# A change to a kernel

A Trainium2 kernel in Tile. Each change is traced through the code before it is run; then its result is given, and at the end why.

## The inputs

From the reference program:

~~~python
D_MODEL = 1024
BATCH = 1
SEQ = 512
DEPTH = 1
DEC_BATCH = 8
DEC_SEQ = 8
PAST_LEN = 2048
PAGE_SIZE = 128
D_CONV = D_MODEL
CONV_WIDTH = 3
HEAD_DIM = 64
N_HEADS = D_MODEL // HEAD_DIM
N_KV_HEADS = 4
GROUP = N_HEADS // N_KV_HEADS
WINDOW = 128
BLOCK = WINDOW
D_FF = 2816
Q_WIDTH = N_HEADS * HEAD_DIM
KV_WIDTH = N_KV_HEADS * HEAD_DIM
IN_WIDTH = 3 * D_CONV + Q_WIDTH + 2 * KV_WIDTH + 2 * D_MODEL
RMS_EPS = 1e-6
NEG_INF = -1e30
kernel_name = 'hybrid_conv_swa_sink_convffn_adaln_step'
_drawn_inputs = setup_inputs
def setup_inputs(seed: int = 0) -> dict:
    key = jax.random.key(seed)
    ks = jax.random.split(key, 24)
    f32 = jnp.float32
    def nrm(k, shape, scale=1.0):
        return jax.random.normal(k, shape, f32) * scale
    buf_len = min(WINDOW, PAST_LEN)
    return {
        'x_prompt': nrm(ks[0], (BATCH, SEQ, D_MODEL)),
        'x_sample': nrm(ks[1], (DEC_BATCH, DEC_SEQ, D_MODEL)),
        'c_prompt': nrm(ks[2], (BATCH, D_MODEL)),
        'c_sample': nrm(ks[3], (DEC_BATCH, D_MODEL)),
        'state_conv': nrm(ks[4], (DEPTH, DEC_BATCH, CONV_WIDTH - 1, D_CONV)),
        'cache_k_win': nrm(ks[5], (DEPTH, DEC_BATCH, buf_len, N_KV_HEADS, HEAD_DIM)),
        'cache_v_win': nrm(ks[6], (DEPTH, DEC_BATCH, buf_len, N_KV_HEADS, HEAD_DIM)),
        'state_ffn_conv': nrm(ks[7], (DEPTH, DEC_BATCH, CONV_WIDTH - 1, D_FF)),
        'norm1_g': 1.0 + nrm(ks[8], (DEPTH, D_MODEL), 0.01),
        'norm2_g': 1.0 + nrm(ks[9], (DEPTH, D_MODEL), 0.01),
        'w_ada': nrm(ks[10], (DEPTH, D_MODEL, 6 * D_MODEL), 0.3 * D_MODEL ** -0.5),
        'b_ada': nrm(ks[11], (DEPTH, 6 * D_MODEL), 0.01),
        'w_in': nrm(ks[12], (DEPTH, D_MODEL, IN_WIDTH), D_MODEL ** -0.5),
        'conv_w': nrm(ks[13], (DEPTH, CONV_WIDTH, D_CONV), CONV_WIDTH ** -0.5),
        'w_conv_out': nrm(ks[14], (DEPTH, D_CONV, D_MODEL), D_CONV ** -0.5),
        'attn_sinks': nrm(ks[15], (DEPTH, N_HEADS)),
        'w_attn_out': nrm(ks[16], (DEPTH, Q_WIDTH, D_MODEL), Q_WIDTH ** -0.5),
        'w_mix_out': nrm(ks[17], (DEPTH, D_MODEL, D_MODEL), D_MODEL ** -0.5),
        'w_up': nrm(ks[18], (DEPTH, D_MODEL, 2 * D_FF), D_MODEL ** -0.5),
        'ffn_conv_w': nrm(ks[19], (DEPTH, CONV_WIDTH, D_FF), CONV_WIDTH ** -0.5),
        'w_down': nrm(ks[20], (DEPTH, D_FF, D_MODEL), D_FF ** -0.5),
        'final_g': 1.0 + nrm(ks[21], (D_MODEL,), 0.01),
    }
def setup_inputs(seed=0):
    import zlib
    import numpy as np
    out = dict(_drawn_inputs(seed))
    spreads = {}
    factors = {'norm1_g': 11.233,
     'norm2_g': 180.612,
     'b_ada': 2.934,
     'attn_sinks': 200.0,
     'final_g': 160.653,
     'state_conv': 8.0,
     'state_ffn_conv': 5.763,
     'w_attn_out': 6.271}
    for name, (base, spread) in spreads.items():
        noise = np.random.default_rng([zlib.crc32(name.encode()), seed]).standard_normal(out[name].shape)
        drawn = base * np.exp(spread * noise) if base else spread * noise
        out[name] = __import__('jax').numpy.asarray(drawn.astype(out[name].dtype))
    for name, factor in factors.items():
        out[name] = (out[name] * factor).astype(out[name].dtype)
    return out
~~~

## The kernel

This version passes the check below. Parts that the changes do not touch are left out, as marked.

~~~python
from contextlib import ExitStack
import numpy as np
import concourse.bass as bass
import concourse.tile as tile
from concourse import mybir
from concourse._compat import with_exitstack
from concourse.masks import make_identity
F32 = mybir.dt.float32
F32R = mybir.dt.float32r
AF = mybir.ActivationFunctionType
ALU = mybir.AluOpType
AX = mybir.AxisListType
P = 128
# ... lines 14 to 18 left out
GRP = [(0, 256), (256, 576)]
# ... lines 20 to 44 left out
    row = np.arange(P)
# ... lines 46 to 51 left out
        at = CNS + q * 2 * P
# ... lines 53 to 61 left out
def step_kernel(ctx: ExitStack, tc: tile.TileContext, ins: dict, outs: list):
    nc = tc.nc
    PSUM = bass.MemoryType.PSUM
# ... lines 65 to 80 left out
    def aux():
        return pa.tile([P, 512], F32, tag="aux", name=nm("aux"))
# ... lines 83 to 130 left out
    def split_w_moved(raw):
# ... lines 132 to 135 left out
        pool.dma_start(lo.bitcast(F32), raw, accum_op=ALU.add)
# ... lines 137 to 155 left out
    def kstep(dst, w, xs, k, groups=(0, 1)):
# ... lines 157 to 159 left out
        for wt, x, st, sp_ in ((hi(k), xh, first, False), (hi(k), xl, False, False), (lo(k), xh, False, last)):
            for g in groups:
                matmul(dst[g], wt, x[:, GRP[g][0] : GRP[g][1]], start=st, stop=sp_)
# ... lines 163 to 170 left out
    def product_g(w, xs, g, bank=None, between=None):
        a = aux() if bank is None else bank
        dst = a[:, : GRP[g][1] - GRP[g][0]]
        for k in range(len(xs)):
            kstep({g: dst}, w, xs, k, (g,))
            if between is not None and k == between[0]:
                between[1]()
        return dst
    class PairOperands:
# ... lines 180 to 183 left out
        def sums(self):
            if not self.r:
                self.r = slot("r0"), slot("r1")
                for r, (hi, lo) in zip(self.r, self.x):
                    dve.tensor_tensor(out=r, in0=hi.bitcast(F32), in1=lo.bitcast(F32), op=ALU.add)
# ... lines 189 to 192 left out
            dve.tensor_tensor(out=t[:, b], in0=r1[:, b], in1=t[:, a], op=ALU.add)
# ... lines 194 to 222 left out
    class BesideOperands:
        def __init__(self, x0, x1, r0, r1, made):
            self.x, self.r, self.made = (x0, x1), (r0, r1), made
        def sums(self):
# ... lines 227 to 229 left out
            dve.tensor_tensor(out=t[:, b], in0=r1[:, b], in1=t[:, a], op=ALU.add)
# ... lines 231 to 250 left out
    class RawOperands:
# ... lines 252 to 258 left out
        def sums(self):
# ... lines 260 to 263 left out
            dve.tensor_tensor(out=t[:, b], in0=r1[:, b], in1=t[:, a], op=ALU.add)
# ... lines 265 to 298 left out
    def pair_weights(ra, rb, moved=""):
        c0, c1 = slice(0, 4), slice(4, 8)
        w = {}
        def add(out, x, y):
            dve.tensor_tensor(out=out, in0=x, in1=y, op=ALU.add)
# ... lines 304 to 308 left out
        def low(name, src):
            hi, lo = w[name]
            if name in moved:
                act.activation(lo, hi.bitcast(F32), AF.Copy, scale=-1.0)
                pool.dma_start(lo.bitcast(F32), src, accum_op=ALU.add)
# ... lines 314 to 317 left out
        def sums1():
            w["raw"] = slot("s3", shape=[P, 4, P])
            add(w["raw"], ra[:, c0], rb[:, c0])
            add(rb[:, c0], rb[:, c0], rb[:, c1])
        def sums2():
            add(ra[:, c0], ra[:, c0], rb[:, c0])
            add(ra[:, c1], ra[:, c1], ra[:, c0])
# ... lines 325 to 339 left out
    def pair_product(w, x, steps, out_a0, out_a1, out_b0, out_b1):
        X, Z = (aux()[:, :HT] for _ in range(2))
        Y = halves(mmps())[1][:, :HT]
        p5 = slot("p5")[:, :HT]
        def part(bank, wn, xn_, more=True):
            (hi, lo), xs = w[wn], x[xn_]
            for k in range(4):
                xh, xl = xs[k]
                passes = (hi(k), xh), (hi(k), xl), (lo(k), xh)
                for n, (wt, xx) in enumerate(passes):
                    matmul(
                        bank, wt, xx, start=not more and k + n == 0, stop=k + n == 5,
                        skip_group_check=more,
# ... lines 353 to 356 left out
        parts = [
# ... lines 358 to 362 left out
            (Z, "s4", "x11", lambda: out_a1(Z, p5, ALU.add)),
# ... lines 364 to 367 left out
        for at, (bank, wn, xn_, after) in enumerate(parts):
# ... lines 369 to 375 left out
    def load(dst, src):
        return tc.keep_in_program_order(nc.sync.dma_start(dst, src))
# ... lines 378 to 441 left out
    xTt = [wp.tile([P, 4, NT], F32, tag="oh", name=nm("xT"), bufs=2) for _ in range(2)]
    xT = [xTt[k // 4][:, k % 4, :] for k in range(NK)]
    def rows_rsqrt(out, src, n=P):
        dve.tensor_scalar(
            out=out, in0=src, scalar1=1.0 / D, scalar2=EPS, op0=ALU.mult, op1=ALU.add
# ... lines 447 to 455 left out
    def turn_in(i, hh):
        n = P if i < 4 else 64
        a = aux()
# ... lines 459 to 468 left out
    def turn_c():
        a = aux()
# ... lines 471 to 473 left out
        a = aux()
        transpose(a[:, :88], par, ident[:88, :88])
        dve.tensor_copy(out=parT, in_=a[:, :88])
    def factors(i0, i1):
        r = rs[:, i0:i1]
        dve.tensor_tensor(out=r, in0=part[:, 0, i0:i1], in1=part[:, 1, i0:i1], op=ALU.add)
        rows_rsqrt(r, r)
    def spread(dst, r, rows):
        matmul(
            dst, r.to_broadcast([P, P]), ident[:, rows[0] : rows[1]], start=True, stop=True
        )
    def spread_group(r, g, rows=(64, P)):
        a = aux()
# ... lines 487 to 493 left out
    def affine(out, sc_blk, g_col, n):
        dve.scalar_tensor_tensor(
# ... lines 496 to 499 left out
            op0=ALU.add,
            op1=ALU.mult,
# ... lines 502 to 504 left out
    def ada1_step(j):
        if j not in ada1_ps:
            ada1_ps[j] = aux()
# ... lines 508 to 514 left out
        row = slot("row", shape=[P, 256])
        act.copy(row, ada1_ps[j][:, :256])
        return row
    def ada1_turn(j, row):
        a = aux()
# ... lines 520 to 525 left out
        dve.tensor_tensor(
            out=out, in0=src[:, 0], in1=bias.unsqueeze(3).to_broadcast([P, 2, 2, 9]), op=ALU.add
        )
        dve.tensor_tensor(out=out, in0=out, in1=src[:, 1], op=ALU.add)
        affine(A1[:, k, :], 8 + 2 * j, 48 + 2 * j, 2)
    def normed(k):
        xn.append(slot("xn"))
        dve.tensor_tensor(out=xn[k], in0=xT[k], in1=R, op=ALU.mult)
    def h_parts(k):
# ... lines 535 to 537 left out
        pool.tensor_tensor(out=d, in0=d, in1=bc(A[:, 1:9]), op=ALU.mult)
        pool.tensor_tensor(out=d, in0=d, in1=bc(B[:, 1:9]), op=ALU.add)
        act.activation(pv(hi), pv(t), AF.Identity, scale=A[:, 0:1], bias=B[:, 0:1])
        done = act.activation(sv(hi), sv(t), AF.Copy).ins
        dve.tensor_scalar(
            out=pv(t), in0=pv(t), scalar1=A[:, 0:1], scalar2=B[:, 0:1], op0=ALU.mult, op1=ALU.add
# ... lines 544 to 560 left out
    wk_parts = [
        [wp.tile([P, NK, P], F32R, tag=tag, name=nm(tag), bufs=S_BUFS) for tag in ("whi", "wlo")]
        for _ in range(3)
# ... lines 564 to 574 left out
    def keep_warm(bank, n):
        for _ in range(n):
# ... lines 577 to 591 left out
    warm = aux()
    normed(0)
    normed(1)
    row = ada1_step(0)
# ... lines 596 to 605 left out
    kps = [halves(mmps()) for _ in range(2)]
# ... lines 607 to 612 left out
    kps.append([aux()[:, :256], aux()[:, :320]])
    row = ada1_step(1)
# ... lines 615 to 626 left out
        row = ada1_step(c)
# ... lines 628 to 668 left out
    V = [slot("V", shape=[P, 2, 256]) for _ in range(3)]
# ... lines 670 to 672 left out
        at = i * P if i < 4 else NT - P
        return t[:, at : at + P]
    for i in range(5):
        ps = aux()
# ... lines 677 to 687 left out
    for i in (3, 4):
        a = aux()
# ... lines 690 to 697 left out
    HALF = (slice(0, 64), slice(64, 128))
    KS, QS, ready = {}, {}, {}
    qS = slot("qS", shape=[P, 2, 2, 4, 2, 2, 8])
    qX = slot("qX", shape=[P, 2, 2, 4, 2, 8])
    def key_parts(hd):
        mine, other = HALF[hd % 2], HALF[1 - hd % 2]
        kh, kl = slot("kh", F32R, [P, 512]), slot("kl", F32R, [P, 512])
        split(kh[mine], kl[mine], pv(kT[hd // 2])[mine])
        for x in (kh, kl):
            nc.gpsimd.dma_start(x[other].bitcast(F32), x[mine].bitcast(F32))
        KS[hd] = kh, kl
    def queries(t, ps=None):
# ... lines 710 to 713 left out
        hd, g2 = t // 2, t % 2
        qq = [slot("q", F32R, [P, 512]) for _ in range(2)]
        for par in range(2):
            nc.scalar.activation(qq[par][HALF[par]], pv(ps)[HALF[par]], AF.Copy, scale=scale)
        for par in range(2):
            q, mine, other = qq[par], HALF[par], HALF[1 - par]
            nc.vector.scalar_tensor_tensor(
                out=low[mine], in0=pv(ps)[mine], scalar=scale, in1=q[mine].bitcast(F32),
                op0=ALU.mult, op1=ALU.subtract,
            )
            nc.gpsimd.dma_start(q[other].bitcast(F32), low[mine].bitcast(F32))
            QS[4 * hd + 2 * g2 + par] = q
            ready[hd] = ticks[0] + Q_TICKS
            dst = qS[:, hd // 2, :, :, par, g2, :] if par == hd % 2 else qX[:, hd // 2, :, :, g2, :]
            nc.vector.tensor_scalar(
                out=dst[mine], in0=sv(ps)[mine].rearrange("p (q b t) -> p q b t", q=2, b=4),
                scalar1=scale, scalar2=None, op0=ALU.mult,
            )
        if g2 == 1:
            par = 1 - hd % 2
            for q in range(2):
                nc.gpsimd.dma_start(
                    qS[HALF[1 - par], hd // 2, q, :, par, :, :].rearrange("p b g t -> p b (g t)"),
                    qX[HALF[par], hd // 2, q].rearrange("p b g t -> p b (g t)"),
# ... lines 738 to 747 left out
    nd = con[:, 0:256]
# ... lines 749 to 754 left out
    nc.vector.tensor_scalar(out=nsnk, in0=snk, scalar1=-1.0, scalar2=None, op0=ALU.mult)
    snks = cp.tile([P, 4], F32, tag="snks", name="snks")
    sel = cp.tile([P, 4, 4], F32, tag="sel", name="sel")
    nc.vector.tensor_tensor(
# ... lines 759 to 761 left out
        op=ALU.mult,
# ... lines 763 to 765 left out
    nc.vector.tensor_scalar(out=nsnks, in0=snks, scalar1=-1.0, scalar2=None, op0=ALU.mult)
    par2 = cp.tile([74, P], F32, tag="par2", name="par2")
    for dst, src in (
        (par2[:66], ins["ffn_conv_w"].rearrange("o a (r c) -> (o a r) c", c=P)),
        (par2[66:], ins["final_g"].rearrange("(r c) -> r c", c=P)),
    ):
        with tc.issue_after(h_ready[0]):
            tc.keep_in_program_order(nc.gpsimd.dma_start(dst, src))
    par2T = cp.tile([P, 74], F32, tag="par2T", name="par2T")
    def state_in(parts, nm_, n):
        t = cp.tile([P, n, 16], F32, tag=nm_, name=nm_)
        ps = aux()
# ... lines 778 to 783 left out
    ot = [wp.tile([P, 4, NT], F32, tag="oh", name=nm("o"), bufs=2) for _ in range(2)]
    def softmax(s, n, sinks, nsinks, w):
# ... lines 786 to 798 left out
        nc.vector.tensor_tensor(out=es, in0=sinks, in1=nmx, op=ALU.add)
        nc.scalar.activation(es, es, AF.Exp)
        nc.vector.tensor_tensor(out=den, in0=den, in1=es, op=ALU.add)
        nc.vector.reciprocal(out=den, in_=den)
        for x in range(n):
            nc.vector.tensor_scalar(
                out=s[x // 2][:, x % 2, :w], in0=s[x // 2][:, x % 2, :w],
                scalar1=den[:, x : x + 1], scalar2=None, op0=ALU.mult,
# ... lines 807 to 816 left out
                caches[q].append(t)
    def decode_scores(q, s, cV):
        kTc = []
        for raw, v in (caches[q][:2], caches[q][2:]):
            cV.append(v)
            a = aux()
            for b in range(2):
                for j in range(2):
                    at = (b * 2 + j) * P
                    transpose(a[:, at : at + P], raw[:, b, j * P : j * P + P], ident)
            t = slot("kTc", shape=[P, 2, 2, P])
            nc.scalar.copy(t.rearrange("p b j w -> p (b j w)"), a)
            kTc.append(t)
            yield False
        s += [slot("s", shape=[P, 2, 256]) for _ in range(2)]
        S = [aux() for _ in range(2)]
        for j in range(2):
            at = j * 256
            lhs = qS[:, j, q].rearrange("p b x g t -> p (b x g t)")
            for b in range(4):
                for hf in range(2):
                    matmul(
                        S[hf][32 * b : 32 * b + 32, at : at + P],
                        lhs[HALF[hf], 32 * b : 32 * b + 32],
                        kTc[b // 2][HALF[hf], b % 2, j, :],
                        start=True, stop=True,
                    )
            for hf in range(2):
                matmul(
                    S[hf][:, at + P : at + 2 * P], lhs[HALF[hf]], tok_cols(kT[j][HALF[hf]], 4),
                    start=True, stop=True,
                )
            for hf in range(2):
                hd = 2 * j + hf
                nc.vector.scalar_tensor_tensor(
                    out=s[j][:, hf, :], in0=nds[:, q, :], scalar=slo[:, hd : hd + 1],
                    in1=S[hf][:, at : at + 256], op0=ALU.mult, op1=ALU.add,
                )
            yield False
        softmax(s, 4, snks, nsnks, 256)
        yield False
    def decode_values(q, s, cV):
        pt = []
        for kt in range(2):
            a = aux()
            for hd in range(4):
                transpose(
                    a[:, hd * P : hd * P + P], s[hd // 2][:, hd % 2, kt * P : kt * P + P], ident
                )
            t = slot("pt", shape=[P, 512])
            nc.scalar.copy(t, a)
            pt.append(t)
            yield False
        yield False
        c = slice(512 + 32 * q, 512 + 32 * q + 32)
        for j in range(2):
            O = aux()
            matmul(O, vt(4)[:, j * P : j * P + P], pt[1], start=True, stop=False)
            p4 = pt[0].rearrange("p (h b r) -> p h b r", h=4, b=4)
            o4 = O.rearrange("p (h b r) -> p h b r", h=4, b=4)
            for b in range(4):
                matmul(
                    o4[:, :, b, :], cV[b // 2][:, b % 2, j * P : j * P + P], p4[:, :, b, :],
                    start=False, stop=(b == 3),
                )
            oX = slot("oX", shape=[P, 2, 32])
            for hf in range(2):
                src = O[HALF[hf]].rearrange("p (h b x g t) -> p h x g b t", h=4, b=4, x=2, g=2)
                src = src[:, 2 * j + hf]
                dst = ot[j][:, 2 * hf : 2 * hf + 2, c]
                nc.scalar.copy(
                    dst[HALF[hf]].rearrange("p g (b t) -> p g b t", b=4), src[:, hf]
                )
                nc.scalar.copy(
                    oX[HALF[hf]].rearrange("p g (b t) -> p g b t", b=4), src[:, 1 - hf]
                )
                nc.sync.dma_start(dst[HALF[1 - hf]], oX[HALF[hf]])
            yield False
    def prompt_scores(hd, i):
        w = 256 if i else P
# ... lines 897 to 915 stand in the diff
        pts = []
        for kt in range(2 if i else 1):
            a = aux()
            for par in range(2):
                for x in range(2):
                    at = (2 * par + x) * P
                    transpose(
                        a[:, at : at + P], ss[x][:, par, kt * P : kt * P + P], ident
                    )
            t = slot("pt", shape=[P, 512])
            nc.scalar.copy(t, a)
            pts.append(t)
        return pts
    def prompt_values(hd, i, pts):
        nkt = len(pts)
        O = aux()
        for n in range(2 * nkt):
            kt, par = n // 2, n % 2
            done = nc.tensor.matmul(
                O[HALF[par], :256],
                vt(i - nkt + 1 + kt)[:, hd * 64 : hd * 64 + 64],
                pts[kt][:, par * 256 : par * 256 + 256],
                start=(kt == 0), stop=(kt == nkt - 1),
            )
            if n:
                tc.keep_in_program_order(done)
        nc.scalar.copy(
            ot[hd // 2][:, 2 * (hd % 2) : 2 * (hd % 2) + 2, i * P : i * P + P],
            O[:, :256].rearrange("p (g c) -> p g c", g=2),
        )
    def attention():
        units = [(hd, i) for hd in range(4) for i in range(4)]
        s, pts = {}, {}
        for n in range(len(units) + 3):
            if n in CACHE_AT:
                cache_load(CACHE_AT.index(n))
            if n < len(units):
                hd, i = units[n]
                while 4 * hd + 3 not in QS or ticks[0] < ready[hd]:
                    yield False
                s[n] = prompt_scores(hd, i)
            yield False
            if n >= 3:
                prompt_values(*units[n - 3], pts.pop(n - 3))
            if 2 <= n <= len(units) + 1:
                pts[n - 2] = prompt_turn(units[n - 2][1], s.pop(n - 2))
            yield False
        filler[1] = .35
        before = None
        for n in range(3):
            s, more = [], []
            if n < 2:
                yield from decode_scores(n, s, more)
            if before is not None:
                yield from before
            before = decode_values(n, s, more)
    sto = cp.tile([P, NF, 18], F32, tag="sto", name="sto")
    def padded():
        t = slot("pad", shape=[P, 594])
        nc.gpsimd.memset(t[:, 0:2], 0.0)
        return t
    def b10(t):
        return t[:, 514:594].rearrange("p (b e) -> p b e", b=8)
    def conv(u, w0, w1, w2, st):
        nc.gpsimd.tensor_copy(out=b10(u)[:, :, 0:2], in_=st.rearrange("p (b e) -> p b e", b=8))
        y = slot("y", shape=[P, 594])
        act.activation(y[:, :592], u[:, 0:592], AF.Copy, scale=w0)
        conv_taps(y, u, w1, w2)
        return y
    def conv_taps(y, u, w1, w2):
        for at, w in ((1, w1), (2, w2)):
            dve.scalar_tensor_tensor(
                out=y[:, :592], in0=u[:, at : at + 592], scalar=w, in1=y[:, :592],
                op0=ALU.mult, op1=ALU.add,
            )
    def conv_times(ps, y):
        t = slot("cy")
        dve.tensor_tensor(out=pv(t), in0=pv(ps), in1=pv(y), op=ALU.mult)
        dve.tensor_tensor(out=b8(sv(t)), in0=b8(sv(ps)), in1=b10(y)[:, :, 0:8], op=ALU.mult)
        return t
# ... lines 996 to 1000 left out
    def state_out(n, dst_p, dst_s):
        for m0 in range(0, n, 4):
            c = min(4, n - m0)
            a = aux()
# ... lines 1005 to 1020 left out
    def modulation(c0):
        ps = aux()
        cols = [[None] * 4 for _ in range(NK)]
# ... lines 1024 to 1034 left out
        row = slot("row", shape=[P, 512])
        nc.scalar.copy(row, ps)
        t = aux()
# ... lines 1038 to 1041 left out
        nc.vector.tensor_tensor(
# ... lines 1043 to 1048 left out
            op=ALU.add,
# ... lines 1050 to 1081 left out
    def branch_outs(m):
        ts, ys = [slot("g") for _ in range(2)], ycv[m : m + 2]
        def first_half(e, ps):
            dve.tensor_tensor(out=ts[e][:, :HT], in0=ps, in1=ys[e][:, :HT], op=ALU.mult)
        def second_half(e, x, y, op):
            t, v = ts[e], ys[e]
            dve.tensor_tensor(out=t[:, HT:], in0=x, in1=y, op=op)
            dve.tensor_tensor(out=t[:, HT:512], in0=t[:, HT:512], in1=v[:, HT:512], op=ALU.mult)
            nc.gpsimd.tensor_tensor(out=b8(sv(t)), in0=b8(sv(t)), in1=b10(v)[:, :, 0:8], op=ALU.mult)
# ... lines 1091 to 1095 left out
    def gate_outs(x, m):
        ta, tb = (slot("sg") for _ in range(2))
# ... lines 1098 to 1122 left out
    def conv_outs(m):
        gs = [gate(0, m + e) for e in range(2)]
        ts = [slot("ya") for _ in range(2)]
        ya.extend(ts)
        late.extend(
            lambda t=t, g=g: dve.tensor_tensor(out=t, in0=t, in1=g, op=ALU.mult) for t, g in zip(ts, gs)
# ... lines 1129 to 1141 left out
    for m in range(NK):
        if m in (5, 6):
            src, dst = ((ins["cache_k_win"], nks), (ins["cache_v_win"], nvs))[m - 5]
            tc.keep_in_program_order(
                nc.gpsimd.dma_start(
                    dst[:, 0:120, :].rearrange("b (x w) c -> b x (w c)", x=2),
# ... lines 1148 to 1162 left out
        if m == 1:
            a = aux()
# ... lines 1165 to 1180 left out
        dve.tensor_tensor(out=u[:, 2:514], in0=pv(ps), in1=pv(c_sb), op=ALU.mult)
        dve.tensor_tensor(
            out=b10(u)[:, :, 2:10], in0=b8(sv(ps)), in1=b8(sv(c_sb)), op=ALU.mult
# ... lines 1184 to 1212 left out
    for n, at in plan.items():
# ... lines 1214 to 1246 left out
    for n, m in enumerate(turn):
# ... lines 1248 to 1266 left out
        dve.tensor_tensor(out=t, in0=ps, in1=t, op=ALU.mult)
        dve.tensor_tensor(out=t, in0=t, in1=ya[m], op=ALU.add)
# ... lines 1269 to 1283 left out
    def residual(ps, xt, blk, c0=0, c1=NT):
        p1 = min(c1, 512)
        dve.scalar_tensor_tensor(
            out=xt[:, c0:p1], in0=ps[:, : p1 - c0], scalar=modT[:, blk, 0:1], in1=xt[:, c0:p1],
            op0=ALU.mult, op1=ALU.add,
        )
        if c1 > 512:
            t = sp.tile([P, 64], F32, tag="rt", name=nm("rt"))
            dve.tensor_tensor(
                out=b8(t), in0=b8(ps[:, p1 - c0 :]), in1=bc(modT[:, blk, 1:9]), op=ALU.mult
            )
            dve.tensor_tensor(out=sv(xt), in0=sv(xt), in1=t, op=ALU.add)
    acc = slot("acc")
    def squares(xt, m, c0=0, c1=NT):
# ... lines 1298 to 1301 left out
        dve.tensor_tensor(
            out=acc[:, c0:c1], in0=acc[:, c0:c1], in1=sq[:, c0:c1], op=ALU.add
# ... lines 1304 to 1307 left out
    x1t = [wp.tile([P, 4, NT], F32, tag="oh", name=nm("x1"), bufs=2) for _ in range(2)]
# ... lines 1309 to 1350 left out
    def norm2_rows(g):
        a = aux()
# ... lines 1353 to 1357 left out
    h2 = [(slot("2h", F32R), slot("2l", F32R)) for _ in range(NK)]
    h2_raw = {}
    def norm2_scale(g, k):
# ... lines 1361 to 1365 left out
        dve.scalar_tensor_tensor(
            out=t[:, c0:p1], in0=x1[k][:, c0:p1], scalar=A2[:, k, 0:1], in1=R[g][:, : p1 - c0],
            op0=ALU.mult, op1=ALU.mult,
        )
        if c1 > 512:
            s = sv(t)
            nc.gpsimd.tensor_tensor(out=b8(s), in0=b8(sv(x1[k])), in1=bc(A2[:, k, 1:9]), op=ALU.mult)
            dve.tensor_tensor(out=s, in0=s, in1=R[g][:, p1 - c0 :], op=ALU.mult)
            nc.gpsimd.tensor_tensor(
                out=b8(s), in0=b8(s), in1=bc(modT[:, 24 + k, 1:9]), op=ALU.add
            )
        return t
    def norm2_parts(g, k, t):
# ... lines 1379 to 1383 left out
        dve.scalar_tensor_tensor(
            out=lo[:, c0:p1], in0=t[:, c0:p1], scalar=B, in1=hi[:, c0:p1].bitcast(F32),
            op0=ALU.add, op1=ALU.subtract,
# ... lines 1387 to 1421 left out
    class TokenTile:
        def __init__(self, i):
            self.i = i
            self.rows = slice(0, P) if i < 4 else slice(64, P)
            self.ps = [aux() for _ in range(2)]
# ... lines 1427 to 1431 left out
        def finish(self, queues):
            r, i = self.rows, self.i
            out = [slot("yo", shape=[P, 512]) for _ in range(2)]
            fr = r3[r, i : i + 1]
            act.activation(out[0][r], self.ps[0][r], AF.Copy, scale=fr)
            dve.tensor_scalar(
                out=out[1][r], in0=self.ps[1][r], scalar1=fr, scalar2=None, op0=ALU.mult
            )
            for hh, queue in enumerate(queues):
                cs = slice(hh * 512, hh * 512 + 512)
                dst = y_p[0, i * P : i * P + P, cs] if i < 4 else y_s.flatten_outer_dims()[:, cs]
                queue.dma_start(dst, out[hh][r])
# ... lines 1444 to 1486 left out
    class FfnPair(FfnTile):
# ... lines 1488 to 1510 left out
        def times(self):
            self.t = t = slot("cy")
            n = 512 - HT
            dve.tensor_tensor(out=t[:, :HT], in0=self.x0, in1=self.y[:, :HT], op=ALU.mult)
            dve.tensor_tensor(out=t[:, HT:512], in0=self.x1[:, :n], in1=self.y[:, HT:512], op=ALU.mult)
            nc.gpsimd.tensor_tensor(
                out=b8(sv(t)), in0=b8(self.x1[:, n:]), in1=b10(self.y)[:, :, 0:8], op=ALU.mult
# ... lines 1518 to 1520 left out
        for at in range(8):
# ... lines 1522 to 1541 left out
    acc2 = [mmps() for _ in range(2)]
    first = [halves(x) for x in acc2] + [None]
    pend = [(0, k) for k in range(NK)] + [(1, k) for k in (0, 4, 1, 5, 2, 6, 3, 7)]
    for at, (g, k) in enumerate(pend):
# ... lines 1546 to 1551 left out
        if at == 0:
            first[2] = [aux()[:, :256], aux()[:, :320]]
        if at < len(pend) - 2:
            for dst, w in zip(first, ws):
                kstep(dst, w, h2, k, (g,))
# ... lines 1557 to 1565 left out
    for dst, w in zip(first, ws):
        for g, k in pend[-2:]:
            kstep(dst, w, h2, k, (g,))
    made2, made3, fa, fc = {}, {}, [], []
    tiles = [FfnTile(m) for m in range(4)]
# ... lines 1571 to 1641 left out
    for m0, m1 in FCH:
        if m0:
            fa = []
        before = None
# ... lines 1646 to 1673 left out
        if m1 < NF:
            pairs = {m1: FfnPair(m1)}
            steps = None
            ps = [mmps() for _ in range(2)]
# ... lines 1678 to 1699 left out
    def summed(m, c0=0, c1=NT, last=False):
        sq = acc3 if m == 0 else slot("sq")
        act.activation(sq[:, c0:c1], x1[m][:, c0:c1], AF.Square)
        if m and not last:
            dve.tensor_tensor(
                out=acc3[:, c0:c1], in0=acc3[:, c0:c1], in1=sq[:, c0:c1], op=ALU.add
# ... lines 1706 to 1709 left out
    def final_rows(g, sq=None):
# ... lines 1711 to 1713 left out
        for n, x in enumerate(parts):
            for i in range(i0, i1):
                dst = a[:, (i - i0) * step : (i - i0) * step + 2]
                matmul(dst, tok_cols(x, i), ones[:, 0:2], start=n == 0, stop=n == len(parts) - 1)
# ... lines 1718 to 1750 left out
    for at, n in ((0, 3), (1, 2), (3, 3), (4, 1), (5, 1)):
# ... lines 1752 to 1770 left out
    after = {}
# ... lines 1772 to 1785 left out
        after = {4: 2 * n, 6: 2 * n + 1}
# ... lines 1787 to 1841 left out
~~~

## The check

Each version is built for the chip and then run in the instruction-level simulator with its race detector on. The run must end, and the outputs must be finite and agree with the reference within bounds. A version can fail by a data race, a semaphore race, a deadlock, NaN or inf, wrong values, a read of memory that it has not written, or a refusal by the build. The simulator fills memory that was never written with NaN and refuses most reads of bytes that still belong to an earlier tile. Tile gives a tile its slot at its first write; tiles of one tag take their slots in the order in which the code first writes them, while other ready work may be reordered; a deadlock over slots is found when the kernel is built.

## Change 1, to the kernel above

~~~diff
--- before.py
+++ after.py
@@ -897,19 +897,20 @@
         k0 = (i - 1) * P if i else 0
         ss = [slot("s", shape=[P, 2, 256]) for _ in range(2)]
         kh, kl = (x[:, k0 : k0 + 256] for x in KS[hd])
-        for x in range(2):
-            S = aux()
-            for e in range(2):
-                q = QS[4 * hd + 2 * x + e][:, i * P : i * P + P]
-                dst = S[:, e * 256 : e * 256 + 256]
-                matmul(dst, q, kh, start=True, stop=False)
-                matmul(dst, q, kl, start=False, stop=True)
-            for e in range(2):
-                nc.vector.scalar_tensor_tensor(
-                    out=ss[x][:, e, :w], in0=nd[:, 256 - w : 256],
-                    scalar=2.0 ** (-8.0 * (4 * hd + 2 * x + e + 1) / 16),
-                    in1=S[:, e * 256 : e * 256 + w], op0=ALU.mult, op1=ALU.add,
-                )
+        q = [QS[4 * hd + n][:, i * P : i * P + P] for n in range(4)]
+        S = [aux() for _ in range(2)]
+        dst = [S[n // 2][:, n % 2 * 256 : n % 2 * 256 + 256] for n in range(4)]
+        for n in range(4):
+            matmul(dst[n], q[n], kh, start=n % 2 == 0, stop=False, skip_group_check=True)
+        for n in (0, 3, 2, 1):
+            mine = HALF[n % 2]
+            matmul(dst[n], q[n][mine], kl[mine], start=False, stop=True, skip_group_check=True)
+        for n in range(4):
+            nc.vector.scalar_tensor_tensor(
+                out=ss[n // 2][:, n % 2, :w], in0=nd[:, 256 - w : 256],
+                scalar=2.0 ** (-8.0 * (4 * hd + n + 1) / 16),
+                in1=dst[n][:, :w], op0=ALU.mult, op1=ALU.add,
+            )
         softmax(ss, 4, snk[:, 4 * hd : 4 * hd + 4], nsnk[:, 4 * hd : 4 * hd + 4], w)
         return ss
     def prompt_turn(i, ss):
~~~

### Trace

1. The diff is one hunk in `prompt_scores`.
- `q` lists four `[P, P]` slices of `QS`, `S` takes two `aux` PSUM tiles at once, and `dst[n]` is a 256-column half of `S[n // 2]`.
- The four `kh` matmuls run first, with `start=n % 2 == 0` and `skip_group_check=True`.
- The four `kl` matmuls run in order (0, 3, 2, 1) on partitions `HALF[n % 2]` only.
- The four `scalar_tensor_tensor` evacuations move after all eight matmuls. No semaphore is written by hand and none is removed.

2. Banks and indices. `aux()` returns `[P, 512]` F32, which is 2048 bytes per partition, one bank.
- n=0: `S[0][:, 0:256]`. n=1: `S[0][:, 256:512]`. n=2: `S[1][:, 0:256]`. n=3: `S[1][:, 256:512]`.
- The expression `n % 2 * 256` evaluates as `(n % 2) * 256`, so with n = 2x + e these are the old `dst`.
- The slope exponent `4 * hd + n + 1` equals `4 * hd + 2 * x + e + 1`, and `ss[n // 2][:, n % 2, :w]` equals `ss[x][:, e, :w]`.
- For i=0, k0=0 and w=128. For i=3, k0=256 and the keys are 256:512, inside `[P, 512]`. The indexing is unchanged.

3. Do the written-bits survive with two groups open in one bank? The Trainium skill, "PSUM — Partial Sum Buffer", states that a `first_mm` matmul clears the bits of the whole bank on the quadrants it writes. A matmul without it overwrites where the bit is clear and adds where it is set. M=128, so all four quadrants are written.
- kh, n=0, start True: clears bank S0, writes 0:256, sets those bits.
- kh, n=1, start False: the bits of 256:512 are clear, so it overwrites and sets them.
- n=2 and n=3 repeat this on S1.
- Each kl matmul finds its bits set and adds.
One `first_mm` per bank over disjoint columns is the idiom that page describes. The accumulation is sound.

4. Do the halved `kl` matmuls keep the value? In `queries`, `nc.scalar.activation(qq[par][HALF[par]], ...)` writes q_hi on `mine`. Then `nc.gpsimd.dma_start(q[other].bitcast(F32), low[mine].bitcast(F32))` puts q_lo on `other`. The tile is stored at `QS[4 * hd + 2 * g2 + par]`, so par = n % 2 and `HALF[n % 2]` holds q_hi. In `key_parts` both `kh` and `kl` are copied from `mine` to `other`, so `kl[HALF[0]]` and `kl[HALF[1]]` are both written and equal.
- Old sum: q_hi·kh + q_lo·kh + q_hi·kl + q_lo·kl.
- New sum: the same without q_lo·kl.
That term is a product of two residuals. `kstep` drops the same term, running only hi·xh, hi·xl and lo·xh. The correct half was chosen, and the loss is second order.

5. Operand legality. `q[n][mine]` and `kl[mine]` start at the same partition, 0 or 64, with K=64, both F32R in SBUF. The output covers 128 PSUM partitions × 256 fp32, inside one bank. The Trainium skill, "TensorE: Matmul & The Clock Gate", states that the tile's row follows the operands' start partition, at 0, 32, 64 or 96. So n=0 and n=2 run on row tile 0, and n=1 and n=3 run on row tile 64. The operands are legal. The wrapper `matmul` is left out, and `pair_product` passes it `skip_group_check` as well.

6. Which row tiles write which bank? The PE queue for one unit is:

| # | matmul | rows | bank |
|---|---|---|---|
| 1 | kh n0 | 0–127 | S0 |
| 2 | kh n1 | 0–127 | S0 |
| 3 | kh n2 | 0–127 | S1 |
| 4 | kh n3 | 0–127 | S1 |
| 5 | kl n0 | 0–63 | S0 |
| 6 | kl n3 | 64–127 | S1 |
| 7 | kl n2 | 0–63 | S1 |
| 8 | kl n1 | 64–127 | S0 |

- 5 and 6 use different row tiles and different banks, so no bank is shared.
- 6 and 7 are adjacent, on row tiles 64 and 0, both into bank S1 on all four quadrants, at columns 256:512 and 0:256.
- 7 and 8 use different row tiles and different banks.
- 5 and 8 use row tiles 0 and 64 into bank S0, with 6 and 7 between them.

7. Is the pair 6, 7 ordered? The tensor-engine page states that matmuls start and end in program order. It also states that matmuls on different row groups run concurrently, starting about 4 ns apart. Program order therefore lets 7 begin while 6 is still streaming its 256 columns. The PSUM page states that different row tiles cannot access one bank at the same time, that software must synchronise them, and that two such writes into one bank × quadrant raise `PSUM_COLLISION`. Disjoint columns do not help, since the rule goes by bank. Tile gives two TensorE instructions queue order only, which falls short across row tiles. So no dependency inserts a wait between the two matmuls. The diff adds none.

8. Could reordering separate them? All inputs of 5–8 were ready when 1–4 issued, so they are ready together. Other PE work may be slotted between them, but no printed line forces this, and queue distance is not a completion wait. The pair recurs in all 16 units (hd 0..3, i 0..3). The pair 5, 8 is weaker: 8 shares rows with 6 and 7 shares rows with 5, which may serialise them in the array. The Trainium skill does not say that this chain counts as synchronisation. The passing `decode_scores` shows a layout that meets the rule: row tile `hf` writes only `S[hf]`, one bank per row tile. The new code puts both parities into each bank.

9. Remaining places.
- Evacuation: each DVE read of `dst[n]` has one PSUM input, and Tile serialises DVE against PE on the same tile's bank. Every column read was written by matmuls 1–4.
- Slots: two `aux` tiles are live at once. The `bufs` of `pa` is left out, but `decode_scores` already holds `S = [aux() for _ in range(2)]`. S0 is first written before S1, and both are released by DVE reads that need only `nd` and the `ss` slots, which were requested as before. No cycle follows from the printed lines.
- SBUF use does not grow.

10. Weighing. Bits, values, operands and slots close on printed lines. The open fault is matmul 6 (`q[3][64:128]` into `S[1][:, 256:512]`) followed by matmul 7 (`q[2][0:64]` into `S[1][:, 0:256]`): two row tiles writing one bank with only queue order between them. It arises in the first unit, hd=0, i=0, and depends on no data. A builder check for this pattern is possible but not shown, and the dropped q_lo·kl term is unlikely to exceed the bounds. The forecast is a PSUM bank conflict reported as a data race.

Verdict before the run: it fails with a data race (chance of passing: 17 in 100).

### Result

The version failed with a data race.

~~~text
PsumBankConflict: PSUM bank conflict (core 0): PE WRITE(aux165_1037) and the earlier PE WRITE(aux165_1037) both use PSUM bank 6, partitions 0-31, and nothing orders them: the earlier instruction is PE instruction #529 and engine PE is only synchronized with PE instructions through #449. PSUM collision: two Tensor Engine matmuls from different row tiles (stationary operands at SBUF partitions 64 and 0, tiling mode 64x128) write the same PSUM bank quadrant (partitions 0-127 and 0-127) without ordering. The PE array runs different row tiles of one tiling mode concurrently; on trn2 this is NRT error 1004 (PSUM_COLLISION) at 4 or more fp32 columns per matmul and silently wrong sums at 1-2 columns.
Prior Instruction I-1043 :  PE Matmult wait:S[DMASW6_49]>=32 out=[dt.float32@aux165_1037_set+256:[[512, 128], [1, 256]]] in=[dt.float32r@kl137_837_set+32768:[[512, 64], [1, 256]], dt.float32r@q147_910_set+32768:[[512, 64], [1, 128]]] start_tensor_calc=False stop_tensor_calc=True tile_size=(64, 128) tile_position=(64, 0) 
Current Instruction I-1044 :  PE Matmult out=[dt.float32@aux165_1037_set:[[512, 128], [1, 256]]] in=[dt.float32r@kl137_837_set:[[512, 64], [1, 256]], dt.float32r@q146_909_set:[[512, 64], [1, 128]]] start_tensor_calc=False stop_tensor_calc=True tile_size=(64, 128) tile_position=(0, 0) 
~~~

## Trying a fix

Steps 6 and 7 found this: I-1043, PE instruction #529, is `kl` for n=3 at tile position (64, 0); I-1044 is n=2 at (0, 0). Both write `aux165_1037` in bank 6. Indexing `S` by parity separates them, as `decode_scores` does; `start` must follow.

~~~diff
--- before.py
+++ after.py
@@ -900,7 +900,7 @@
         q = [QS[4 * hd + n][:, i * P : i * P + P] for n in range(4)]
         S = [aux() for _ in range(2)]
-        dst = [S[n // 2][:, n % 2 * 256 : n % 2 * 256 + 256] for n in range(4)]
+        dst = [S[n % 2][:, n // 2 * 256 : n // 2 * 256 + 256] for n in range(4)]
         for n in range(4):
-            matmul(dst[n], q[n], kh, start=n % 2 == 0, stop=False, skip_group_check=True)
+            matmul(dst[n], q[n], kh, start=n < 2, stop=False, skip_group_check=True)
         for n in (0, 3, 2, 1):
             mine = HALF[n % 2]
~~~

Row tile 0 now writes only `S[0]` and row tile 64 only `S[1]`, so every pair of `kl` matmuls in one bank shares a row tile. The `kh` matmuls of n=0 and n=1 clear one bank each; n=2 and n=3 find clear bits. Two banks are still used, and evacuation follows `dst[n]`. The remaining risks are the value bounds without q_lo·kl and a reordering of the `kh` matmuls; both look small. Chance of passing: 88 in 100.

The patched version passed the check.

The run confirms that the `kl` matmuls no longer collide, and that bits, slots and values hold without the q_lo·kl term; the patched version was not run on a chip. The patch cures the fault: it adds no wait and keeps the half-height matmuls and the order (0, 3, 2, 1). Its two lines were tested only together. It gives up no part of the change, and no other printed place needs the same repair.

## Why change 1 failed

The rule is in the message and in the PSUM page that step 3 names: different row tiles may not write one bank quadrant at once, and software must order them. The two agree on error 1004 from 4 fp32 columns up. These matmuls write 256 columns each, so a chip would be harmed too (not run). Before the change, the matmuls here spanned all 128 rows, so they formed no separate row tiles.

The trace in hindsight. Steps 6 and 7 decided it and hold: the table put the two `kl` matmuls of `S[1]` side by side. Step 8 does not show that all inputs of 5–8 were ready when 1–4 issued. Matmuls 1–4 do not read `kl`, one half of which `key_parts` fills by DMA, and matmul 6 carries a wait on a DMA. The forecast does not suffer, since that wait stands before matmul 6 and none stands between 6 and 7. Step 5 left the `matmul` wrapper unseen and step 9 left the `bufs` of `pa` unseen. The runs settle both: the build accepted the operands and found no slot cycle. The second suspect of step 8, n=0 and n=1 in `S[0]`, is not reported and stays undecided, since the patched version no longer has it.

To carry over. When a matmul is narrowed to fewer than 128 rows, list the row tile, PSUM bank and quadrants of every such matmul. Check that no two row tiles of one tiling mode write one bank quadrant unless a wait on completion or an explicit drain orders them; one bank per row tile is the simple way. Disjoint columns and program order do not keep two row tiles apart in one bank.
